# A change to a kernel

A Trainium2 kernel in Tile. Each change is traced through the code before it is run; then its result is given, and at the end why.

## The inputs

From the reference program:

~~~python
D_MODEL = 2048
BATCH = 1
SEQ = 512
DEPTH = 1
N_MIXERS = 2
GRID_W = 64
NA_HEADS = 16
NA_HEAD_DIM = D_MODEL // NA_HEADS
WIN_H = 8
WIN_W = 16
ML_PROJ_FACTOR = 2
ML_INNER = ML_PROJ_FACTOR * D_MODEL
ML_HEADS = 4
ML_HEAD_DIM = ML_INNER // ML_HEADS
ML_QKV_BLOCK = 4
ML_CONV_K = 4
ML_CHUNK = 64
MLP_HIDDEN = 4 * D_MODEL
RMS_EPS = 1e-6
LN_EPS = 1e-5
kernel_name = 'hybrid_natten_mlstm_encoder'
_drawn_inputs = setup_inputs
def setup_inputs(seed: int = 0) -> dict:
    key = jax.random.key(seed)
    ks = iter(jax.random.split(key, 32))
    nrm = lambda shape, s: jax.random.normal(next(ks), shape, jnp.float32) * s
    n_a = (DEPTH + N_MIXERS - 1) // N_MIXERS
    n_m = DEPTH // N_MIXERS
    D, I, NH = D_MODEL, ML_INNER, ML_HEADS
    f_bias = jnp.tile(jnp.linspace(3.0, 6.0, NH, dtype=jnp.float32), 2)
    return {
        'x': nrm((BATCH, SEQ, D), 1.0),
        'norm_mix': 1.0 + nrm((DEPTH, D), 0.02),
        'norm_mlp': 1.0 + nrm((DEPTH, D), 0.02),
        'na_w_qkv': nrm((n_a, D, 3 * D), D ** -0.5),
        'na_q_gain': 1.0 + nrm((n_a, NA_HEAD_DIM), 0.02),
        'na_k_gain': 1.0 + nrm((n_a, NA_HEAD_DIM), 0.02),
        'na_rel_bias': nrm((n_a, NA_HEADS, 2 * WIN_H - 1, 2 * WIN_W - 1), 0.1),
        'na_w_o': nrm((n_a, D, D), D ** -0.5),
        'ml_w_up': nrm((n_m, D, 2 * I), D ** -0.5),
        'ml_conv_w': nrm((n_m, ML_CONV_K, I), ML_CONV_K ** -0.5),
        'ml_conv_b': nrm((n_m, I), 0.02),
        'ml_w_q': nrm((n_m, I // ML_QKV_BLOCK, ML_QKV_BLOCK, ML_QKV_BLOCK), ML_QKV_BLOCK ** -0.5),
        'ml_w_k': nrm((n_m, I // ML_QKV_BLOCK, ML_QKV_BLOCK, ML_QKV_BLOCK), ML_QKV_BLOCK ** -0.5),
        'ml_w_v': nrm((n_m, I // ML_QKV_BLOCK, ML_QKV_BLOCK, ML_QKV_BLOCK), ML_QKV_BLOCK ** -0.5),
        'ml_w_ig': nrm((n_m, 3 * I, 2 * NH), (3 * I) ** -0.5),
        'ml_b_ig': nrm((n_m, 2 * NH), 0.1),
        'ml_w_fg': nrm((n_m, 3 * I, 2 * NH), (3 * I) ** -0.5),
        'ml_b_fg': f_bias[None, :] + nrm((n_m, 2 * NH), 0.1),
        'ml_out_norm': 1.0 + nrm((n_m, I), 0.02),
        'ml_skip': 1.0 + nrm((n_m, I), 0.02),
        'ml_w_down': nrm((n_m, I, D), I ** -0.5),
        'mlp_w1': nrm((DEPTH, D, MLP_HIDDEN), D ** -0.5),
        'mlp_w2': nrm((DEPTH, MLP_HIDDEN, D), MLP_HIDDEN ** -0.5),
    }
def setup_inputs(seed=0):
    import zlib
    import numpy as np
    out = dict(_drawn_inputs(seed))
    spreads = {}
    factors = {'norm_mix': 8.0,
     'norm_mlp': 8.889,
     'na_q_gain': 8.0,
     'na_k_gain': 8.0,
     'na_rel_bias': 3.809}
    for name, (base, spread) in spreads.items():
        noise = np.random.default_rng([zlib.crc32(name.encode()), seed]).standard_normal(out[name].shape)
        drawn = base * np.exp(spread * noise) if base else spread * noise
        out[name] = __import__('jax').numpy.asarray(drawn.astype(out[name].dtype))
    for name, factor in factors.items():
        out[name] = (out[name] * factor).astype(out[name].dtype)
    return out
~~~

## The kernel

This version passes the check below.

~~~python
from contextlib import ExitStack
import numpy as np
import concourse.bass as bass
import concourse.tile as tile
from concourse import mybir
from concourse.masks import make_identity
from concourse._compat import with_exitstack
F32 = mybir.dt.float32
F32R = mybir.dt.float32r
BF16 = mybir.dt.bfloat16
AF = mybir.ActivationFunctionType
ALU = mybir.AluOpType
AX = mybir.AxisListType
P = 128
T = 512
D = 2048
KT = D // P
ROWS, COLS = 8, 64
HEADS = 16
WIN_W = 16
HID = 8192
NCH = HID // D
QB = 4
NG = D // T
EPS = 1e-6
SCALE = float(P) ** -0.5
NEG = -3.0e38
KEYS = ((0, 3), (0, 1), (1, 2), (2, 3))
REACH = ((0, 1), (1, 2), (2, 3), (3, 0))
SPAN = ((0, 192, 64), (64, 320, 0), (192, 448, 0), (320, 512, 0))
WARM = 8
STEP, WAIT, PAIR = 1, 5, 3
class Unit:
    def __init__(self, name, src, act, done, kind):
        self.name, self.src, self.act, self.done, self.kind = name, src, act, done, kind
        self.n = KT // 4 if kind == "narrow" else KT
        self.raw, self.parts, self.ps = {}, {}, None
        self.load, self.before, self.after, self.lag = None, None, None, 0
@with_exitstack
def natten_mlp_kernel(ctx, tc, x_t, gains, w_qkv, bias, w_o, w1, w2, out_t):
    nc = tc.nc
    const = ctx.enter_context(tc.tile_pool(name="const", bufs=1))
    act = ctx.enter_context(tc.tile_pool(name="act", bufs=KT))
    res = ctx.enter_context(tc.tile_pool(name="res", bufs=KT))
    work = ctx.enter_context(tc.tile_pool(name="work", bufs=32))
    raw = ctx.enter_context(tc.tile_pool(name="raw", bufs=5))
    hl = ctx.enter_context(tc.tile_pool(name="hl", bufs=4))
    small = ctx.enter_context(tc.tile_pool(name="small", bufs=8))
    psum = ctx.enter_context(tc.tile_pool(name="psum", bufs=8, space=bass.MemoryType.PSUM))
    def wtile(name, dt=F32):
        return work.tile([P, T], dt, tag="w", name=name)
    def bank(name):
        return psum.tile([P, T], F32, tag="b", name=name)
    def ttile(name):
        return small.tile([P, T], F32, tag="t", name=name, bufs=2)
    def pair(in_act, name):
        if in_act:
            return (act.tile([P, T], F32R, tag="h", name=f"{name}h"), act.tile([P, T], F32R, tag="l", name=f"{name}l"))
        return wtile(f"{name}h", F32R), wtile(f"{name}l", F32R)
    def split(*args, **kwargs):
        steps = split_steps(*args, **kwargs)
        while True:
            try:
                next(steps)
            except StopIteration as end:
                return end.value
    def split_steps(src, name, in_act=False, gain=None):
        h, l = pair(in_act, name)
        if gain is None:
            nc.scalar.activation(h, src, AF.Copy)
            yield STEP
            nc.vector.tensor_tensor(out=l, in0=src, in1=h.bitcast(F32), op=ALU.subtract)
        else:
            nc.scalar.activation(h, src, AF.Copy, scale=gain)
            yield STEP
            nc.vector.scalar_tensor_tensor(out=l, in0=src, scalar=gain, in1=h.bitcast(F32),
                                           op0=ALU.mult, op1=ALU.subtract)
        return h, l
    warm = const.tile([P, T], BF16, name="warm")
    nc.vector.memset(warm, 1.0)
    ps = bank("warm")
    for _ in range(WARM):
        nc.tensor.matmul(out=ps, lhsT=warm[:, :P], rhs=warm, start=True, stop=True)
    gain = const.tile([P, 2 * KT + 2], F32, name="gain")
    nc.scalar.dma_start(out=gain, in_=gains)
    g_mix, g_mlp = gain[:, :KT], gain[:, KT:2 * KT]
    g_q, g_k = gain[:, 2 * KT:2 * KT + 1], gain[:, 2 * KT + 1:]
    nc.scalar.preload_act_table_set("natural_log_exp_and_others")
    ident = const.tile([P, P], F32, name="ident")
    make_identity(nc, ident)
    ones_r = {}
    for n in (P, D):
        tmp = ttile(f"ones_{n}")
        nc.vector.memset(tmp[:, :P], 1.0 / n)
        ones_r[n] = const.tile([P, P], F32R, name=f"ones_r_{n}")
        nc.vector.tensor_copy(out=ones_r[n], in_=tmp[:, :P])
    eps = const.tile([P, 1], F32, name="eps")
    nc.vector.memset(eps, EPS)
    side = []
    pos = [0]
    def later(lag, fn):
        side.append((pos[0] + lag, fn))
    def start(steps):
        wait = next(steps, None)
        if wait is not None:
            later(wait, lambda: start(steps))
    def run_side(until):
        while True:
            due = sorted((s for s in side if s[0] <= until), key=lambda s: s[0])
            if not due:
                return
            for s in due:
                side.remove(s)
                s[1]()
    def load_raw(u, i):
        if i % 2:
            return
        t = raw.tile([P, 2, T], F32, tag="raw", name=f"w_{u.name}_{i}")
        if u.load is not None and i == 0:
            for m in range(2):
                nc.sync.dma_start(out=t[:, m], in_=u.src[m * P:(m + 1) * P])
                u.load(m)
        elif u.kind != "narrow":
            nc.sync.dma_start(out=t, in_=u.src[i * P:(i + 2) * P].rearrange("(k p) n -> p k n", p=P))
        else:
            nc.sync.dma_start(out=t.rearrange("p a (k n) -> p (a k) n", n=P),
                              in_=u.src[i * T:(i + 2) * T].rearrange("(k p) n -> p k n", p=P))
        if u.load is not None and i:
            u.load(i)
            u.load(i + 1)
        u.raw[i], u.raw[i + 1] = t[:, 0], t[:, 1]
    def split_raw(u, i, gap):
        h = hl.tile([P, T], F32R, tag="wh", name=f"wh_{u.name}_{i}")
        l = hl.tile([P, T], F32R, tag="wl", name=f"wl_{u.name}_{i}")
        s = u.raw.pop(i)
        u.parts[i] = (h, l)
        if gap:
            nc.scalar.activation(h, s, AF.Copy)
            yield gap
        else:
            nc.vector.tensor_copy(out=h, in_=s)
        nc.vector.tensor_tensor(out=l, in0=s, in1=h.bitcast(F32), op=ALU.subtract)
    def multiply(u, i):
        if u.ps is None:
            u.ps = [bank(f"mm_{u.name}_{j}") for j in range(1 if u.kind == "narrow" else 4)]
        wh, wl = u.parts.pop(i)
        ops = []
        for n in range(4):
            c = slice(n * P, (n + 1) * P)
            k, ps = (4 * i + n, u.ps[0]) if u.kind == "narrow" else (i, u.ps[n])
            ah, al = u.act[k]
            if u.kind == "tokens":
                halves = ((ah[:, c], wh), (ah[:, c], wl), (al[:, c], wh))
            else:
                halves = ((wh[:, c], ah), (wh[:, c], al), (wl[:, c], ah))
            ops += [(ps, k, m, a, b) for m, (a, b) in enumerate(halves)]
        if pos[0] == 0:
            ops.sort(key=lambda op: op[2])
        for n, (ps, k, m, a, b) in enumerate(ops):
            nc.tensor.matmul(out=ps, lhsT=a, rhs=b, start=(k == 0 and m == 0), stop=(k == KT - 1 and m == 2))
            if n % 3 == 2:
                pos[0] += 1
                if n < 11:
                    run_side(pos[0])
    def run(chunks):
        AHEAD, LOAD = 3, 9
        loaded = prepared = 0
        for n, (u, i) in enumerate(chunks):
            while loaded < min(n + LOAD + 1, len(chunks)):
                load_raw(*chunks[loaded])
                loaded += 1
            if u.before is not None and n:
                u.before(i)
            while prepared < min(n + (AHEAD if n else 1) + 1, len(chunks)):
                start(split_raw(*chunks[prepared], 0 if prepared == 0 else 2 * STEP))
                prepared += 1
            if n == 0:
                u.before(i)
            multiply(u, i)
            if u.after is not None:
                u.after(i)
            if i == u.n - 1 and u.lag:
                later(u.lag, lambda u=u: u.done(u.ps))
            elif i == u.n - 1:
                u.done(u.ps)
            run_side(pos[0])
    rstd = const.tile([P, T], F32, name="rstd")
    def inverse_rms(sq, n, name, new):
        half = P // 2
        t = ttile(f"{name}t")
        nc.scalar.activation(t[:half], sq[half:], AF.Copy)
        yield STEP
        nc.vector.tensor_tensor(out=t[:half], in0=t[:half], in1=sq[:half], op=ALU.add)
        yield STEP
        parts = new(f"{name}s", F32R)
        nc.scalar.activation(parts[:half], t[:half], AF.Copy)
        yield STEP
        nc.vector.tensor_tensor(out=parts[half:], in0=t[:half], in1=parts[:half].bitcast(F32), op=ALU.subtract)
        yield WAIT
        ms = bank(f"ms_{name}")
        nc.tensor.matmul(out=ms, lhsT=ones_r[n], rhs=parts, start=True, stop=True)
        yield STEP
        y, r = new(f"{name}y", F32), new(f"{name}n", F32)
        nc.scalar.activation(y, ms, AF.Ln, bias=eps)
        yield STEP
        nc.scalar.activation(y, y, AF.Exp, scale=-0.5)
        yield STEP
        nc.scalar.activation(r, y, AF.Square, scale=0.5 ** 0.5)
        yield STEP
        nc.vector.scalar_tensor_tensor(out=r, in0=ms, scalar=eps, in1=r, op0=ALU.add, op1=ALU.mult)
        yield STEP
        nc.vector.scalar_tensor_tensor(out=r, in0=r, scalar=-1.5, in1=y, op0=ALU.add, op1=ALU.mult)
        yield STEP
        return r, y
    xa, xt = [], {}
    sq_sum = const.tile([P, T], F32, name="sq_sum")
    r_mix = const.tile([P, QB], F32, name="r_mix")
    def load_x(k):
        xt[k] = wtile(f"x_{k}")
        nc.sync.dma_start(out=xt[k], in_=x_t[k * P:(k + 1) * P])
    def enter_x(k):
        xa.append(split(xt[k], f"x{k}", in_act=True, gain=g_mix[:, k:k + 1]))
    def add_square(k, total, src, sq):
        nc.scalar.activation(sq if k else total, src, AF.Square)
        if k:
            nc.gpsimd.tensor_tensor(out=total, in0=total, in1=sq, op=ALU.add)
    def norm_x():
        r, _ = yield from inverse_rms(sq_sum, D, "x", wtile)
        nc.scalar.activation(rstd, r, AF.Copy, scale=-1.0)
        ps = bank("r_mix")
        for j in range(QB):
            nc.tensor.transpose(out=ps[:, j * P:(j + 1) * P], in_=rstd[:, j * P:(j + 1) * P], identity=ident)
        nc.vector.tensor_copy(out=r_mix, in_=ps[:, ::P])
    oa = [None] * HEADS
    heads_out = []
    vs = {}
    bts = {}
    def enter_head(h):
        oa[h] = split(heads_out[h], f"oa_{h}", in_act=True)
    def load_bias(h):
        if h < HEADS:
            bts[h] = wtile(f"bt_{h}")
            nc.sync.dma_start(out=bts[h], in_=bias[h])
    def v_done(g):
        def done(ps):
            vs[g] = [split(ps[j], f"v{g}_{j}", gain=r_mix[:, j:j + 1]) for j in range(QB)]
        return done
    class Head:
        def __init__(self, h):
            self.h = h
            self.p = {}
        def normed(self, which, gain, ps):
            name = f"{which}{self.h}"
            q = wtile(f"{name}r")
            nc.vector.tensor_tensor(out=q, in0=ps[0], in1=rstd, op=ALU.mult)
            yield STEP
            sq = ttile(f"{name}q")
            nc.scalar.activation(sq, q, AF.Square)
            yield STEP
            r, y = yield from inverse_rms(sq, P, name, wtile)
            cut = 64 if which == "q" else 0
            for dst, src in ((slice(cut, T), slice(0, T - cut)), (slice(0, cut), slice(T - cut, T))):
                if src.start < T:
                    nc.vector.scalar_tensor_tensor(out=y[:, dst], in0=q[:, src], scalar=gain, in1=r[:, src],
                                                   op0=ALU.mult, op1=ALU.mult)
            yield STEP
            return (yield from split_steps(y, name))
        def query(self, ps):
            self.q = yield from self.normed("q", g_q, ps)
        def attend(self, ps):
            h = self.h
            load_bias(h + 1)
            self.k = yield from self.normed("k", g_k, ps)
            yield WAIT
            start(self.scores(0))
            yield PAIR
            yield from self.scores(1)
            yield WAIT
            pt = []
            for n in range(2):
                ps = bank(f"pt_{h}_{n}")
                for i, tile_ in enumerate((2 * n, 2 * n + 1)):
                    for m, b in enumerate(REACH[tile_]):
                        key = KEYS[b].index(tile_) * P
                        nc.tensor.transpose(out=ps[:, (2 * i + m) * P:(2 * i + m + 1) * P],
                                            in_=self.p[b][:, key:key + P], identity=ident)
                pt.append(ps)
            yield STEP
            for n in range(2):
                ph, pl = yield from split_steps(pt[n], f"p{h}_{n}")
                pt += [(ph[:, :256], pl[:, :256]), (ph[:, 256:], pl[:, 256:])]
            yield WAIT
            o = bank(f"o_{h}")
            c = slice((h % 4) * P, (h % 4 + 1) * P)
            for n, (ph, pl) in enumerate(pt[2:]):
                vh, vl = (z[:, c] for z in vs[h // 4][n])
                q0, q1, off = SPAN[n]
                ph, pl, dst = ph[:, off:off + q1 - q0], pl[:, off:off + q1 - q0], o[:, q0:q1]
                for m, (a, b) in enumerate(((vh, ph), (vh, pl), (vl, ph))):
                    nc.tensor.matmul(out=dst, lhsT=a, rhs=b, start=(n + m == 0), stop=(n == 3 and m == 2),
                                     skip_group_check=True)
            yield STEP
            r = res.tile([P, T], F32, tag="r", name=f"at_{h}")
            nc.scalar.activation(r, o, AF.Copy)
            heads_out.append(r)
            if h == HEADS - 1:
                enter_head(h)
        def scores(self, n):
            h = self.h
            s = bank(f"s_{h}_{n}")
            for i in range(2):
                b = 2 * n + i
                q = [z[:, b * P:(b + 1) * P] for z in self.q]
                if b == 0:
                    k = [z.rearrange("p (n m) -> p n m", m=P)[:, 0::3, :] for z in self.k]
                else:
                    k = [z[:, (b - 1) * P:(b + 1) * P] for z in self.k]
                o = s[:, i * 256:(i + 1) * 256]
                nc.tensor.matmul(out=o, lhsT=q[0], rhs=k[0], start=True, stop=False)
                nc.tensor.matmul(out=o, lhsT=q[0], rhs=k[1], start=False, stop=False)
                nc.tensor.matmul(out=o, lhsT=q[1], rhs=k[0], start=False, stop=True)
            yield STEP
            t = wtile(f"t_{h}_{n}")
            halves = [t[:, i * 256:(i + 1) * 256] for i in range(2)]
            if n == 0:
                nc.vector.scalar_tensor_tensor(out=t, in0=s, scalar=SCALE, in1=bts[h], op0=ALU.mult, op1=ALU.add)
            else:
                bt = bts.pop(h)
                for i in range(2):
                    nc.vector.scalar_tensor_tensor(out=halves[i], in0=s[:, i * 256:(i + 1) * 256], scalar=SCALE,
                                                   in1=bt[:, 256:], op0=ALU.mult, op1=ALU.add)
            yield STEP
            st = small.tile([P, 6], F32, tag="st", name=f"st_{h}_{n}")
            nc.vector.tensor_reduce(out=st[:, 0:2], in_=t.rearrange("p (b k) -> p b k", b=2), axis=AX.X, op=ALU.max,
                                    negate=True)
            yield STEP
            for i in range(2):
                nc.scalar.activation(halves[i], halves[i], AF.Exp, bias=st[:, i:i + 1], accum_out=st[:, 2 + i:3 + i])
            yield STEP
            nc.vector.reciprocal(out=st[:, 4:6], in_=st[:, 2:4])
            for i in range(2):
                nc.vector.tensor_scalar(out=halves[i], in0=halves[i], scalar1=st[:, 4 + i:5 + i], scalar2=None,
                                        op0=ALU.mult)
                self.p[2 * n + i] = halves[i]
    def run_on(steps):
        return lambda ps: start(steps(ps))
    units = []
    for g in range(NG):
        u = Unit(f"v{g}", w_qkv[:, 2 * D + g * T:2 * D + (g + 1) * T], xa, v_done(g), "tokens")
        units.append(u)
        for h in range(4 * g, 4 * g + 4):
            hd = Head(h)
            units.append(Unit(f"q{h}", w_qkv[:, h * P:(h + 1) * P], xa, run_on(hd.query), "narrow"))
            units.append(Unit(f"k{h}", w_qkv[:, D + h * P:D + (h + 1) * P], xa, run_on(hd.attend), "narrow"))
    def enter_ahead(i):
        for k in ((0, 1) if i == 0 else (i + 1,) if i + 1 < KT else ()):
            enter_x(k)
        if i == KT // 2:
            load_bias(0)
    def squares(i):
        add_square(i, sq_sum, xt[i], xt[i])
        if i == KT - 1:
            start(norm_x())
    units[0].after = squares
    units[0].load, units[0].lag = load_x, 12 * STEP + WAIT + 2
    units[0].before = enter_ahead
    units[-1].after = lambda i: later(2, lambda: enter_head(i))
    acc, xb = [], []
    def load_residual(g):
        def before(i):
            if g == 0 and i + 4 < HEADS - 1:
                enter_head(i + 4)
            if i == 0:
                for f in range(4 * g, 4 * g + 4):
                    acc.append(res.tile([P, T], F32, tag="r", name=f"acc_{f}"))
                    nc.sync.dma_start(out=acc[f], in_=x_t[f * P:(f + 1) * P])
        return before
    def o_done(g):
        def done(ps):
            for f in range(4 * g, 4 * g + 4):
                nc.vector.tensor_tensor(out=acc[f], in0=ps[f % 4], in1=acc[f], op=ALU.add)
                xb.append(split(acc[f], f"a{f}", gain=g_mlp[:, f:f + 1]))
                add_square(f, sq_sum, acc[f], ttile(f"asq_{f}") if f else None)
            if g == NG - 1:
                start(norm_a())
        return done
    def norm_a():
        yield 8
        r, _ = yield from inverse_rms(sq_sum, D, "a", lambda name, dt: act.tile([P, T], dt, tag="h", name=name))
        nc.scalar.activation(rstd, r, AF.Copy, scale=-1.0)
    for g in range(NG):
        u = Unit(f"o{g}", w_o[:, g * T:(g + 1) * T], oa, o_done(g), "wide")
        u.before = load_residual(g)
        units.append(u)
    ha = {}
    def h_done(c):
        def done(ps):
            for s in ps:
                z = ttile(f"z_{c}_{len(ha[c])}")
                nc.vector.scalar_tensor_tensor(out=z, in0=s, scalar=0.0, in1=rstd, op0=ALU.max, op1=ALU.mult)
                nc.scalar.activation(z, z, AF.Square)
                ha[c].append(split(z, f"ha_{c}_{len(ha[c])}", in_act=True))
        return done
    def y_done(c, f0):
        def done(ps):
            for f, s in enumerate(ps, f0):
                nc.vector.tensor_tensor(out=acc[f], in0=acc[f], in1=s, op=ALU.add)
                if c == NCH - 1:
                    nc.sync.dma_start(out=out_t[f * P:(f + 1) * P], in_=acc[f])
        def last(ps):
            f = KT - 1
            for i, queue in enumerate((nc.sync, nc.scalar)):
                half = slice(i * 256, (i + 1) * 256)
                nc.vector.tensor_tensor(out=acc[f][:, half], in0=acc[f][:, half], in1=ps[0][:, half], op=ALU.add)
                queue.dma_start(out=out_t[f * P:(f + 1) * P, half], in_=acc[f][:, half])
        if c == NCH - 1 and f0 == KT - 1:
            return last
        return done
    for c in range(NCH):
        ha[c] = []
        for g in range(NG):
            col = c * D + g * T
            units.append(Unit(f"h{c}_{g}", w1[:, col:col + T], xb, h_done(c), "wide"))
        rows = slice(c * D, (c + 1) * D)
        for g in range(NG):
            if c == NCH - 1 and g == NG - 1:
                for f in range(4 * g, 4 * g + 4):
                    units.append(Unit(f"y{c}_{g}_{f}", w2[rows, f * P:(f + 1) * P], ha[c], y_done(c, f), "narrow"))
            else:
                units.append(Unit(f"y{c}_{g}", w2[rows, g * T:(g + 1) * T], ha[c], y_done(c, 4 * g), "wide"))
    run([(u, i) for u in units for i in range(u.n)])
    run_side(1 << 30)
def kernel(**inputs):
    import concourse.bacc as bacc
    from concourse.bass_utils import run_bass_kernel_spmd
    a = {k: np.asarray(v) for k, v in inputs.items()}
    rb = a["na_rel_bias"][0]
    bias = np.full((HEADS, P, 2 * 2 * P), NEG, np.float32)
    r = np.arange(ROWS)[:, None, None]
    i = np.arange(ROWS)[None, None, :]
    u = np.arange(WIN_W)[None, :, None]
    for cl in range(WIN_W):
        rows = slice(cl * ROWS, (cl + 1) * ROWS)
        first, off = (u - cl + 7, P) if cl < 8 else (u - (cl - 8) + 15, 0)
        bias[:, rows, off:off + P] = rb[:, i - r + 7 + 0 * u, first + 0 * (i + r)].reshape(HEADS, ROWS, P)
        off = 2 * P + cl * ROWS
        bias[:, rows, off:off + P] = rb[:, i - r + 7 + 0 * u, u + 7 + 0 * (i + r)].reshape(HEADS, ROWS, P)
    ins = {
        "x_t": a["x"].reshape(ROWS, COLS, D).transpose(2, 1, 0).reshape(D, T),
        "gains": np.concatenate([a["norm_mix"].reshape(KT, P), a["norm_mlp"].reshape(KT, P),
                                 a["na_q_gain"].reshape(1, P), a["na_k_gain"].reshape(1, P)]).T,
        "w_qkv": a["na_w_qkv"][0],
        "bias": bias,
        "w_o": a["na_w_o"][0],
        "w1": a["mlp_w1"][0],
        "w2": a["mlp_w2"][0],
    }
    nc = bacc.Bacc("TRN2", target_bir_lowering=False, num_devices=1)
    arrays, args = {}, []
    for name, v in ins.items():
        v = np.ascontiguousarray(v)
        arrays[f"in_{name}"] = v
        args.append(nc.dram_tensor(f"in_{name}", v.shape, mybir.dt.from_np(v.dtype), kind="ExternalInput").ap())
    out = nc.dram_tensor("out_0", (D, T), F32, kind="ExternalOutput").ap()
    with tile.TileContext(nc) as tc:
        natten_mlp_kernel(tc, *args, out)
    res = run_bass_kernel_spmd(nc, [arrays], core_ids=[0])
    y = res.results[0]["out_0"].reshape(D, COLS, ROWS).transpose(2, 1, 0)
    return np.ascontiguousarray(y).reshape(a["x"].shape)
~~~

## The check

Each version is built for the chip and then run in the instruction-level simulator with its race detector on. The run must end, and the outputs must be finite and agree with the reference within bounds. A version can fail by a data race, a semaphore race, a deadlock, NaN or inf, wrong values, a read of memory that it has not written, or a refusal by the build. The simulator fills memory that was never written with NaN and refuses most reads of bytes that still belong to an earlier tile. Tile gives a tile its slot at its first write; tiles of one tag take their slots in the order in which the code first writes them, while other ready work may be reordered; a deadlock over slots is found when the kernel is built.

## Change 1, to the kernel above

~~~diff
--- before.py
+++ after.py
@@ -25,6 +25,9 @@
 EPS = 1e-6
 SCALE = float(P) ** -0.5
 NEG = -3.0e38
+HALF = T // 2
+NB = KT // 4
+TILES, RAWS, HLS = 73, 6, 3
 KEYS = ((0, 3), (0, 1), (1, 2), (2, 3))
 REACH = ((0, 1), (1, 2), (2, 3), (3, 0))
 SPAN = ((0, 192, 64), (64, 320, 0), (192, 448, 0), (320, 512, 0))
@@ -36,26 +39,38 @@
         self.n = KT // 4 if kind == "narrow" else KT
         self.raw, self.parts, self.ps = {}, {}, None
         self.load, self.before, self.after, self.lag = None, None, None, 0
+class Pair:
+    FIRST, SECOND = (1, 5, 6, 4), (2, 3, 7)
+    BANK = {1: "x", 2: "x", 5: "z", 3: "z", 6: "y", 7: "y", 4: "w"}
+    QUARTER = {1: (0, 0), 5: (0, 1), 6: (1, 1), 4: (1, 0), 2: (1, 0), 3: (1, 1), 7: (0, 1)}
+    CHAIN = {5: 1, 6: 5, 4: 6, 7: 3}
+    def __init__(self, name, w, row, col, comb, take):
+        self.name, self.w, self.row, self.col, self.comb, self.take = name, w, row, col, comb, take
+        self.raw, self.parts, self.banks, self.after = {}, {}, {}, None
+        self.t, self.u, self.p4, self.p5 = {}, {}, {}, {}
+    def chunks(self):
+        return [(self, (m, b)) for stage in (self.FIRST, self.SECOND) for b in range(NB) for m in stage]
+    def quarter(self, m, b):
+        r, c = self.QUARTER[m]
+        r, c = self.row + (4 * b + 2 * r) * P, self.col + c * T
+        return self.w[r:r + 2 * P, c:c + T].rearrange("(k p) n -> p k n", p=P)
 @with_exitstack
 def natten_mlp_kernel(ctx, tc, x_t, gains, w_qkv, bias, w_o, w1, w2, out_t):
     nc = tc.nc
     const = ctx.enter_context(tc.tile_pool(name="const", bufs=1))
-    act = ctx.enter_context(tc.tile_pool(name="act", bufs=KT))
-    res = ctx.enter_context(tc.tile_pool(name="res", bufs=KT))
-    work = ctx.enter_context(tc.tile_pool(name="work", bufs=32))
-    raw = ctx.enter_context(tc.tile_pool(name="raw", bufs=5))
-    hl = ctx.enter_context(tc.tile_pool(name="hl", bufs=4))
+    tiles = ctx.enter_context(tc.tile_pool(name="tiles", bufs=TILES))
+    raw = ctx.enter_context(tc.tile_pool(name="raw", bufs=RAWS))
+    hl = ctx.enter_context(tc.tile_pool(name="hl", bufs=HLS))
+    dram = ctx.enter_context(tc.tile_pool(name="dram", bufs=1, space=bass.MemoryType.DRAM))
     small = ctx.enter_context(tc.tile_pool(name="small", bufs=8))
     psum = ctx.enter_context(tc.tile_pool(name="psum", bufs=8, space=bass.MemoryType.PSUM))
     def wtile(name, dt=F32):
-        return work.tile([P, T], dt, tag="w", name=name)
+        return tiles.tile([P, T], dt, tag="w", name=name)
     def bank(name):
         return psum.tile([P, T], F32, tag="b", name=name)
     def ttile(name):
-        return small.tile([P, T], F32, tag="t", name=name, bufs=2)
-    def pair(in_act, name):
-        if in_act:
-            return (act.tile([P, T], F32R, tag="h", name=f"{name}h"), act.tile([P, T], F32R, tag="l", name=f"{name}l"))
+        return wtile(name)
+    def pair(name):
         return wtile(f"{name}h", F32R), wtile(f"{name}l", F32R)
     def split(*args, **kwargs):
         steps = split_steps(*args, **kwargs)
@@ -64,8 +79,8 @@
                 next(steps)
             except StopIteration as end:
                 return end.value
-    def split_steps(src, name, in_act=False, gain=None):
-        h, l = pair(in_act, name)
+    def split_steps(src, name, gain=None):
+        h, l = pair(name)
         if gain is None:
             nc.scalar.activation(h, src, AF.Copy)
             yield STEP
@@ -113,6 +128,10 @@
                 side.remove(s)
                 s[1]()
     def load_raw(u, i):
+        if isinstance(u, Pair):
+            t = u.raw[i] = raw.tile([P, 2, T], F32, tag="raw", name=f"w_{u.name}_{i[0]}")
+            nc.sync.dma_start(out=t, in_=u.quarter(*i))
+            return
         if i % 2:
             return
         t = raw.tile([P, 2, T], F32, tag="raw", name=f"w_{u.name}_{i}")
@@ -128,18 +147,77 @@
         if u.load is not None and i:
             u.load(i)
             u.load(i + 1)
-        u.raw[i], u.raw[i + 1] = t[:, 0], t[:, 1]
-    def split_raw(u, i, gap):
-        h = hl.tile([P, T], F32R, tag="wh", name=f"wh_{u.name}_{i}")
-        l = hl.tile([P, T], F32R, tag="wl", name=f"wl_{u.name}_{i}")
-        s = u.raw.pop(i)
-        u.parts[i] = (h, l)
-        if gap:
+        u.raw[i] = t
+    def split_raw(u, i, first):
+        if not isinstance(u, Pair) and i % 2:
+            return
+        name = f"{u.name}_{i[0] if isinstance(u, Pair) else i}"
+        s = u.raw[i]
+        if isinstance(u, Pair):
+            m, b = i
+            if m in u.CHAIN:
+                nc.vector.tensor_tensor(out=s, in0=s, in1=u.raw[u.CHAIN[m], b], op=ALU.add)
+                yield STEP
+        h = hl.tile([P, 2, T], F32R, tag="wh", name=f"wh_{name}")
+        l = hl.tile([P, 2, T], F32R, tag="wl", name=f"wl_{name}")
+        if isinstance(u, Pair):
+            u.parts[i] = (h, l)
+        else:
+            u.parts[i], u.parts[i + 1] = (h[:, 0], l[:, 0]), (h[:, 1], l[:, 1])
+        if first:
+            nc.vector.tensor_copy(out=h[:, 0], in_=s[:, 0])
+            nc.vector.tensor_tensor(out=l[:, 0], in0=s[:, 0], in1=h[:, 0].bitcast(F32), op=ALU.subtract)
+            nc.scalar.activation(h[:, 1], s[:, 1], AF.Copy)
+            nc.vector.tensor_tensor(out=l[:, 1], in0=s[:, 1], in1=h[:, 1].bitcast(F32), op=ALU.subtract)
+        else:
             nc.scalar.activation(h, s, AF.Copy)
-            yield gap
-        else:
-            nc.vector.tensor_copy(out=h, in_=s)
-        nc.vector.tensor_tensor(out=l, in0=s, in1=h.bitcast(F32), op=ALU.subtract)
+            yield 2 * STEP
+            nc.vector.tensor_tensor(out=l, in0=s, in1=h.bitcast(F32), op=ALU.subtract)
+    def multiply_pair(u, i):
+        m, b = i
+        x = u.BANK[m]
+        if x not in u.banks:
+            u.banks[x] = [bank(f"{x}_{u.name}_{j}") for j in range(2)]
+        wh, wl = u.parts.pop(i)
+        ah, al = u.comb[b][m]
+        for k in range(2):
+            for j in range(2):
+                c = slice(k * HALF + j * P, k * HALF + (j + 1) * P)
+                for n, (a, w) in enumerate(((ah, wh), (ah, wl), (al, wh))):
+                    nc.tensor.matmul(out=u.banks[x][j], lhsT=a[:, c], rhs=w[:, k],
+                                     start=(m in u.FIRST and b + k + n == 0), stop=(b == NB - 1 and k == 1 and n == 2),
+                                     skip_group_check=True)
+                pos[0] += 1
+                if 2 * k + j < 3:
+                    run_side(pos[0])
+        if b == NB - 1:
+            start(evict(u, m))
+        if u.after is not None:
+            u.after(m, b)
+        run_side(pos[0])
+    def evict(u, m):
+        x, n = u.banks[u.BANK[m]], u.name
+        for j in range(2):
+            if m == 1:
+                u.t[j] = wtile(f"t_{n}_{j}")
+                nc.scalar.activation(u.t[j], x[j], AF.Copy)
+            elif m == 5:
+                u.p5[j] = wtile(f"p5_{n}_{j}")
+                nc.vector.tensor_tensor(out=u.p5[j], in0=u.t[j], in1=x[j], op=ALU.subtract)
+            elif m == 6:
+                u.u[j] = wtile(f"u_{n}_{j}")
+                nc.vector.tensor_tensor(out=u.u[j], in0=x[j], in1=u.t[j], op=ALU.subtract)
+            elif m == 4:
+                u.p4[j] = u.t[j]
+                nc.vector.tensor_tensor(out=u.p4[j], in0=x[j], in1=u.t[j], op=ALU.subtract)
+            elif m == 2:
+                u.take(j, 0, x[j], None)
+            elif m == 3:
+                u.take(j, 1, x[j], u.u[j])
+            else:
+                u.take(2 + j, 0, x[j], u.p4[j])
+                u.take(2 + j, 1, x[j], u.p5[j], True)
+            yield STEP
     def multiply(u, i):
         if u.ps is None:
             u.ps = [bank(f"mm_{u.name}_{j}") for j in range(1 if u.kind == "narrow" else 4)]
@@ -163,17 +241,20 @@
                 if n < 11:
                     run_side(pos[0])
     def run(chunks):
-        AHEAD, LOAD = 3, 9
         loaded = prepared = 0
         for n, (u, i) in enumerate(chunks):
-            while loaded < min(n + LOAD + 1, len(chunks)):
+            while loaded < len(chunks) and loaded <= n + (4 if isinstance(chunks[loaded][0], Pair) else 9):
                 load_raw(*chunks[loaded])
                 loaded += 1
-            if u.before is not None and n:
+            if not isinstance(u, Pair) and u.before is not None and n:
                 u.before(i)
-            while prepared < min(n + (AHEAD if n else 1) + 1, len(chunks)):
-                start(split_raw(*chunks[prepared], 0 if prepared == 0 else 2 * STEP))
+            while prepared < len(chunks) and prepared <= n + (
+                    1 if n == 0 else 2 if isinstance(chunks[prepared][0], Pair) else 3):
+                start(split_raw(*chunks[prepared], prepared == 0))
                 prepared += 1
+            if isinstance(u, Pair):
+                multiply_pair(u, i)
+                continue
             if n == 0:
                 u.before(i)
             multiply(u, i)
@@ -184,7 +265,7 @@
             elif i == u.n - 1:
                 u.done(u.ps)
             run_side(pos[0])
-    rstd = const.tile([P, T], F32, name="rstd")
+    rstd = wtile("rstd")
     def inverse_rms(sq, n, name, new):
         half = P // 2
         t = ttile(f"{name}t")
@@ -213,13 +294,13 @@
         yield STEP
         return r, y
     xa, xt = [], {}
-    sq_sum = const.tile([P, T], F32, name="sq_sum")
+    sq_sum = wtile("sq_sum")
     r_mix = const.tile([P, QB], F32, name="r_mix")
     def load_x(k):
         xt[k] = wtile(f"x_{k}")
         nc.sync.dma_start(out=xt[k], in_=x_t[k * P:(k + 1) * P])
     def enter_x(k):
-        xa.append(split(xt[k], f"x{k}", in_act=True, gain=g_mix[:, k:k + 1]))
+        xa.append(split(xt[k], f"x{k}", gain=g_mix[:, k:k + 1]))
     def add_square(k, total, src, sq):
         nc.scalar.activation(sq if k else total, src, AF.Square)
         if k:
@@ -236,7 +317,7 @@
     vs = {}
     bts = {}
     def enter_head(h):
-        oa[h] = split(heads_out[h], f"oa_{h}", in_act=True)
+        oa[h] = split(heads_out[h], f"oa_{h}")
     def load_bias(h):
         if h < HEADS:
             bts[h] = wtile(f"bt_{h}")
@@ -300,7 +381,7 @@
                     nc.tensor.matmul(out=dst, lhsT=a, rhs=b, start=(n + m == 0), stop=(n == 3 and m == 2),
                                      skip_group_check=True)
             yield STEP
-            r = res.tile([P, T], F32, tag="r", name=f"at_{h}")
+            r = wtile(f"at_{h}")
             nc.scalar.activation(r, o, AF.Copy)
             heads_out.append(r)
             if h == HEADS - 1:
@@ -365,70 +446,194 @@
     units[0].load, units[0].lag = load_x, 12 * STEP + WAIT + 2
     units[0].before = enter_ahead
     units[-1].after = lambda i: later(2, lambda: enter_head(i))
-    acc, xb = [], []
+    acc = []
+    x1_t = [dram.tile([T, T], F32, name=f"x1_{g}", tag=f"x1_{g}") for g in range(NG)]
+    xc = [{} for _ in range(NB)]
+    sq_a = wtile("sq_a")
+    def parts_of(dst, m, src, name):
+        h, l = pair(name)
+        view = lambda z: z.rearrange("p (k n) -> p k n", k=2)
+        nc.scalar.activation(view(h), src, AF.Copy)
+        yield STEP
+        nc.vector.tensor_tensor(out=view(l), in0=src, in1=view(h).bitcast(F32), op=ALU.subtract)
+        dst[m] = (h, l)
+        yield STEP
+    def left_sides(dst, xa_, xb_, name, first, second, held):
+        a11, a21, a12, a22 = (z[:, :, c:c + HALF] for z in (xa_, xb_) for c in (0, HALF))
+        def new(what):
+            return wtile(f"{what}_{name}").rearrange("p (k n) -> p k n", k=2)
+        if first:
+            s1, s2, s4 = new("s1"), new("s2"), new("s4")
+            nc.vector.tensor_tensor(out=s1, in0=a22, in1=a21, op=ALU.subtract)
+            yield STEP
+            yield from parts_of(dst, 1, a11, f"a1_{name}")
+            nc.vector.tensor_tensor(out=s2, in0=a11, in1=s1, op=ALU.subtract)
+            yield STEP
+            yield from parts_of(dst, 5, s1, f"a5_{name}")
+            nc.vector.tensor_tensor(out=s4, in0=a12, in1=s2, op=ALU.subtract)
+            yield STEP
+            yield from parts_of(dst, 6, s2, f"a6_{name}")
+            yield from parts_of(dst, 4, a22, f"a4_{name}")
+            held[name] = s4
+        if second:
+            yield from parts_of(dst, 2, a12, f"a2_{name}")
+            s3 = new("s3")
+            nc.vector.scalar_tensor_tensor(out=s3, in0=a11, scalar=-1.0, in1=a21, op0=ALU.mult, op1=ALU.subtract)
+            yield from parts_of(dst, 3, held.pop(name), f"a3_{name}")
+            yield from parts_of(dst, 7, s3, f"a7_{name}")
     def load_residual(g):
         def before(i):
             if g == 0 and i + 4 < HEADS - 1:
                 enter_head(i + 4)
             if i == 0:
                 for f in range(4 * g, 4 * g + 4):
-                    acc.append(res.tile([P, T], F32, tag="r", name=f"acc_{f}"))
+                    acc.append(wtile(f"acc_{f}"))
                     nc.sync.dma_start(out=acc[f], in_=x_t[f * P:(f + 1) * P])
         return before
+    def two(name):
+        return raw.tile([P, 2, T], F32, tag="two", name=name, bufs=2)
+    def enter_acc(g):
+        yield (36 if g == 2 else 0) + STEP
+        xa_, xb_ = two(f"xa_{g}"), two(f"xb_{g}")
+        for i, dst in enumerate((xa_[:, 0], xa_[:, 1], xb_[:, 0], xb_[:, 1])):
+            f = 4 * g + i
+            nc.scalar.activation(dst, acc[f], AF.Copy, scale=g_mlp[:, f:f + 1])
+            yield STEP
+        yield from left_sides(xc[g], xa_, xb_, f"x{g}", True, True, {})
     def o_done(g):
         def done(ps):
-            for f in range(4 * g, 4 * g + 4):
-                nc.vector.tensor_tensor(out=acc[f], in0=ps[f % 4], in1=acc[f], op=ALU.add)
-                xb.append(split(acc[f], f"a{f}", gain=g_mlp[:, f:f + 1]))
-                add_square(f, sq_sum, acc[f], ttile(f"asq_{f}") if f else None)
-            if g == NG - 1:
-                start(norm_a())
+            for i, f in enumerate(range(4 * g, 4 * g + 4)):
+                nc.vector.tensor_tensor(out=acc[f], in0=ps[i], in1=acc[f], op=ALU.add)
+                nc.gpsimd.dma_start(out=x1_t[g][i * P:(i + 1) * P], in_=acc[f])
+                add_square(f, sq_a, acc[f], ttile(f"asq_{f}") if f else None)
+            start(enter_acc(g))
         return done
+    r_a = const.tile([P, QB], F32, name="r_a")
     def norm_a():
-        yield 8
-        r, _ = yield from inverse_rms(sq_sum, D, "a", lambda name, dt: act.tile([P, T], dt, tag="h", name=name))
-        nc.scalar.activation(rstd, r, AF.Copy, scale=-1.0)
+        r, _ = yield from inverse_rms(sq_a, D, "a", wtile)
+        ps = bank("r_a")
+        for j in range(QB):
+            nc.tensor.transpose(out=ps[:, j * P:(j + 1) * P], in_=r[:, j * P:(j + 1) * P], identity=ident)
+        yield STEP
+        nc.vector.tensor_scalar(out=r_a, in0=ps[:, ::P], scalar1=-1.0, scalar2=None, op0=ALU.mult)
     for g in range(NG):
         u = Unit(f"o{g}", w_o[:, g * T:(g + 1) * T], oa, o_done(g), "wide")
         u.before = load_residual(g)
         units.append(u)
-    ha = {}
-    def h_done(c):
-        def done(ps):
-            for s in ps:
-                z = ttile(f"z_{c}_{len(ha[c])}")
-                nc.vector.scalar_tensor_tensor(out=z, in0=s, scalar=0.0, in1=rstd, op0=ALU.max, op1=ALU.mult)
-                nc.scalar.activation(z, z, AF.Square)
-                ha[c].append(split(z, f"ha_{c}_{len(ha[c])}", in_act=True))
-        return done
-    def y_done(c, f0):
-        def done(ps):
-            for f, s in enumerate(ps, f0):
-                nc.vector.tensor_tensor(out=acc[f], in0=acc[f], in1=s, op=ALU.add)
-                if c == NCH - 1:
-                    nc.sync.dma_start(out=out_t[f * P:(f + 1) * P], in_=acc[f])
-        def last(ps):
-            f = KT - 1
-            for i, queue in enumerate((nc.sync, nc.scalar)):
-                half = slice(i * 256, (i + 1) * 256)
-                nc.vector.tensor_tensor(out=acc[f][:, half], in0=acc[f][:, half], in1=ps[0][:, half], op=ALU.add)
-                queue.dma_start(out=out_t[f * P:(f + 1) * P, half], in_=acc[f][:, half])
-        if c == NCH - 1 and f0 == KT - 1:
-            return last
-        return done
+    chunks = [(u, i) for u in units for i in range(u.n)]
+    FP = HID // (2 * T)
+    z_t = [dram.tile([2 * T, T], F32, name=f"z_{i}", tag=f"z_{i}") for i in range(FP)]
+    y_sum = {(c, n): dram.tile([P, T], F32, name=f"y_{c}_{n}", tag=f"y_{c}_{n}") for c in range(QB) for n in range(NG)}
+    windows = []
+    def turned(src, name, func, dst):
+        def task():
+            ps = bank(name)
+            for j in range(4):
+                nc.tensor.transpose(out=ps[:, j * P:(j + 1) * P], in_=src(j), identity=ident)
+            def leave():
+                t = wtile(f"{name}s")
+                nc.scalar.activation(t, ps, func)
+                nc.gpsimd.dma_start(out=dst, in_=t)
+            later(STEP, leave)
+        return task
+    def join(src, add, minus):
+        if minus:
+            nc.vector.tensor_tensor(out=add, in0=add, in1=src, op=ALU.subtract)
+        else:
+            nc.vector.tensor_tensor(out=add, in0=src, in1=add, op=ALU.add)
+        return add
+    def take_hidden(p):
+        zs = {}
+        def take(c, half, src, add, minus=False):
+            if add is None:
+                t = wtile(f"z_{p}_{c}_{half}")
+            else:
+                t = join(src, add, minus)
+                src = t
+            nc.scalar.activation(t, src, AF.Relu, scale=r_a[:, c:c + 1])
+            zs[c, half] = t
+            if len(zs) == 8:
+                for n in range(8):
+                    cols = slice((n % 4) * P, (n % 4 + 1) * P)
+                    windows.append(turned(lambda j, n=n, cols=cols: zs[j, n // 4][:, cols], f"zt_{p}_{n}",
+                                          AF.Square, z_t[p][n * P:(n + 1) * P]))
+        return take
+    def turn_residual(g):
+        xs = [two(f"x1_{g}_{i}") for i in range(2)]
+        for i, t in enumerate(xs):
+            nc.sync.dma_start(out=t, in_=x1_t[g][2 * i * P:2 * (i + 1) * P].rearrange("(k p) n -> p k n", p=P))
+        for c in range(QB):
+            windows.append(turned(lambda j, c=c: xs[j // 2][:, j % 2, c * P:(c + 1) * P], f"x1t_{g}_{c}", AF.Copy,
+                                  y_sum[c, g]))
+    def take_out(p, last):
+        ys = {}
+        def prefetch():
+            for c in range(QB):
+                for half in range(2):
+                    ys[c, half] = wtile(f"ys_{p}_{c}_{half}")
+                    nc.sync.dma_start(out=ys[c, half], in_=y_sum[c, 2 * p + half])
+        def take(c, half, src, add, minus=False):
+            rows, cols = slice(c * P, (c + 1) * P), slice((2 * p + half) * T, (2 * p + half + 1) * T)
+            if add is not None:
+                if last:
+                    nc.vector.tensor_tensor(out=add, in0=add, in1=ys[c, half], op=ALU.add)
+                t = join(src, add, minus)
+            elif last:
+                t = join(src, ys[c, half], False)
+            else:
+                t = wtile(f"c_{p}_{c}_{half}")
+                nc.scalar.activation(t, src, AF.Copy)
+            if last:
+                nc.sync.dma_start(out=out_t[rows, cols], in_=t)
+            else:
+                nc.gpsimd.dma_start(out=y_sum[c, 2 * p + half], in_=t, accum_op=ALU.add)
+        return take, prefetch
+    def window():
+        if windows:
+            windows.pop(0)()
+    def pass_on(dst, block):
+        held, two_ = {}, {}
+        def after(m, b):
+            name = f"z{block}_{b}"
+            if m in (1, 2):
+                two_[b] = two(f"xa_{name}_{m}"), two(f"xb_{name}_{m}")
+                for i, t in enumerate(two_[b]):
+                    row = (4 * b + 2 * i) * P
+                    src = z_t[2 * block + row // (2 * T)][row % (2 * T):row % (2 * T) + 2 * P]
+                    nc.sync.dma_start(out=t, in_=src.rearrange("(k p) n -> p k n", p=P))
+            elif m in (4, 7):
+                start(left_sides(dst[b], *two_[b], name, m == 4, m == 7, held))
+        return after
+    pairs, comb = [], xc
+    for p in range(FP):
+        u = Pair(f"h{p}", w1, 0, 2 * p * T, comb, take_hidden(p))
+        pairs.append(u)
+    zc = [[{} for _ in range(NB)] for _ in range(NCH)]
     for c in range(NCH):
-        ha[c] = []
-        for g in range(NG):
-            col = c * D + g * T
-            units.append(Unit(f"h{c}_{g}", w1[:, col:col + T], xb, h_done(c), "wide"))
-        rows = slice(c * D, (c + 1) * D)
-        for g in range(NG):
-            if c == NCH - 1 and g == NG - 1:
-                for f in range(4 * g, 4 * g + 4):
-                    units.append(Unit(f"y{c}_{g}_{f}", w2[rows, f * P:(f + 1) * P], ha[c], y_done(c, f), "narrow"))
-            else:
-                units.append(Unit(f"y{c}_{g}", w2[rows, g * T:(g + 1) * T], ha[c], y_done(c, 4 * g), "wide"))
-    run([(u, i) for u in units for i in range(u.n)])
+        for p in range(2):
+            take, prefetch = take_out(p, c == NCH - 1)
+            u = Pair(f"y{c}_{p}", w2, c * D, 2 * p * T, zc[c], take)
+            u.prefetch = prefetch if c == NCH - 1 else None
+            pairs.append(u)
+    for n, u in enumerate(pairs):
+        hand = None
+        if n >= FP - 1 and (n - FP + 1) % 2 == 0 and n < len(pairs) - 1:
+            block = (n - FP + 1) // 2
+            hand = pass_on(zc[block], block)
+        def after(m, b, n=n, u=u, hand=hand):
+            if m == 1 and b == 0 and 1 <= n <= NG:
+                later(STEP, lambda: turn_residual(n - 1))
+            if m in u.SECOND:
+                if n == 0 and m == 2 and b == 0:
+                    start(norm_a())
+                window()
+            if m == 4 and b == NB - 1 and n >= FP and u.prefetch is not None:
+                u.prefetch()
+            if hand is not None:
+                hand(m, b)
+        u.after = after
+        chunks += u.chunks()
+    run(chunks)
     run_side(1 << 30)
 def kernel(**inputs):
     import concourse.bacc as bacc
@@ -461,9 +666,9 @@
         v = np.ascontiguousarray(v)
         arrays[f"in_{name}"] = v
         args.append(nc.dram_tensor(f"in_{name}", v.shape, mybir.dt.from_np(v.dtype), kind="ExternalInput").ap())
-    out = nc.dram_tensor("out_0", (D, T), F32, kind="ExternalOutput").ap()
+    out = nc.dram_tensor("out_0", (T, D), F32, kind="ExternalOutput").ap()
     with tile.TileContext(nc) as tc:
         natten_mlp_kernel(tc, *args, out)
     res = run_bass_kernel_spmd(nc, [arrays], core_ids=[0])
-    y = res.results[0]["out_0"].reshape(D, COLS, ROWS).transpose(2, 1, 0)
+    y = res.results[0]["out_0"].reshape(COLS, ROWS, D).transpose(1, 0, 2)
     return np.ascontiguousarray(y).reshape(a["x"].shape)
~~~

### Trace

1. The diff, in order.
   - Constants `TILES, RAWS, HLS = 73, 6, 3`, and class `Pair` (seven-product schedule).
   - Pools: act, res, work and small "t" merge into tag "w", 73 slots. Tag "raw" gets 6 × 4 KiB, "wh"/"wl" 3 × 4 KiB, "two" 2 × 4 KiB. DRAM tiles are added.
   - `load_raw`/`split_raw` work on `[P,2,T]`. `multiply_pair` and `evict` use banks x, z, y, w.
   - `run` lookahead becomes 4 loads and 2 splits for pairs.
   - `rstd` and `sq_sum` move to "w", and `sq_a` is new there.
   - `left_sides`, `enter_acc`, `norm_a`, `turned`, `take_hidden`, `take_out`, `pass_on` are new. The output becomes (T, D).

2. Space, in bytes per partition: w 73×2048=149504, raw 24576, two 8192, wh+wl 24576, sum 206848. Const: warm 1024, gain 160, ident 512, ones 1024, three small tiles 96, giving 2816. st is 256. Total 209920. The Trainium skill gives about 208 KiB usable, so about 2,900 remain.

3. Is the algebra right? Let A=[a b; c d], B=[e f; g h]. `a11, a21, a12, a22` run over feature half, then token half, so a21=c and a12=b. s1=d−c, s2=a−d+c, s4=b−a+d−c, s3=−a−c. `CHAIN` gives e+f, e+f+h, e+f+g+h for 5, 6, 4, and f+h for 7.
   - x: P1+P2=ae+bg.
   - z+u: P5+P3+P6−P1. P5+P6=a(e+f)+(a−d+c)h; adding P3 gives ae+af+bh; less P1, af+bh.
   - y+p4: P6+P7+P4−P1=ce+dg.
   - p5−y: P1−P5−P6−P7=cf+dh, which `join(..., True)` computes.
   All four quadrants agree.

4. Accumulation flags. `start=(m in u.FIRST and b + k + n == 0)` fires once per bank, each bank being a whole 2 KiB. m=2, 3, 7 continue in x, z, y with start False after m=1, 5, 6. By the skill's PSUM page the stop flag changes nothing and bits stay set, so they add. `evict` reads P1, P5, P6 between the stages, before the second stage adds onto them; Tile orders readers and writers.

5. Banks. FIRST holds 2+2+2+2=8. After m=4 is evicted w frees two; in SECOND `ms_a`, `r_a` and one transpose per chunk use them, each leaving one position later. In the next pair, x, z, y and w between them take the banks freed by m=2, m=3 and m=7 and the two freed by m=4. No ninth live bank appears.

6. Raw chain and hl. At chunk n, loads reach n+4 and splits n+2. m=5 adds raw[1,b] in place before its own split; m=6 then reads that sum, which nothing later alters. `parts` is set one position later, read eight later. hl holds n, n+1, n+2: three slots. In units the live pairs at n=3 are 2, 4, 6: three slots.

7. Can tag "w" run out in attention? Near k15: xa 32, rstd 1, vs 8, fourteen heads less three entered plus six split tiles 17, sum 58, with head temporaries near 10. At the o2/o3 border: oa 32, xc0 and xc1 28, sq_a 1, acc 8..11 and 12..15 8, sum 69, with asq tiles passing. `enter_acc(2)` waits 37 positions, so about nine oa pairs (18 tiles) are gone before its 17 tiles start. This closes.

8. The hidden stage: xc 56, zs of the previous pair 8, t/p5/u 6 (p4 reuses t), a staging tile: about 71 or 72. Windows: 8, or 12 in pairs 1 to 4, against 12 SECOND chunks, so each queue drains in one pair.

9. Pair 7 hands over to zc[0]: does it deadlock? Each finished b frees 8 FIRST tiles and takes 8, plus a held s4. At SECOND position 0: old 24, new 24, s4 3, zs 8, t/p5/u 6 = 65. s1, a1, s2, a5, s4, a6, a4 would bring 74 at position 10, but (2,0) and (3,0) have freed four by then. After (7,0): old 18, new 32, held 4, zs 8, 6 = 68; a2 2, s3 1, a3 2 gives 73 at position 15. Before a7, s4, the (2,1) pair and four `zs` tiles free 7; a7's two and a staging tile give 69. It fits exactly. Only instructions emitted earlier must free slots, so no wait points forward.

10. Tag "two" in the same pair. The load after (1,b+1) comes at +4 positions, while `left_sides` of b reads a22 until +10. That load waits there for its slot, and at worst the sync queue waits behind it. Does anything before +10 need a later sync load? Chunk (6,b+1) starts at +8 and splits up to its n+2, whose load was issued at (1,b+1), ahead of the stalled DMA. The cycle does not close. In SECOND, `left_sides` started after (7,b) last reads "two" at +2, before the load after (2,b+1); the load after (2,0) still meets the reads of b=3 until +10, as in FIRST.

11. DRAM data. z_t[p] is written in pair p+1's SECOND. Block 0 at pair 7 reads z_t 0, 1; block 3 at pair 13 reads 6, 7, written by pair 8. y_sum is first written from x1 in pairs 1–4, accumulated in pairs 8–13 by gpsimd DMAs, and prefetched in 14 and 15. Tracked tiles supply the waits the skill demands around accumulating DMAs, and gpsimd is the queue it names for accumulate.

12. r_a. `norm_a` starts after the first SECOND chunk of pair 0 and ends about 17 positions later; its first reader comes after (2,3), nine chunks on. r is negative and `scalar1=-1.0` restores the sign; Relu then Square matches the old order. `ps[:, ::P]` gives one column per token block, indexed by c.

13. Operands: `join` has one PSUM input; gpsimd touches no PSUM; transposes are fp32 with fp32 identity. `ys` adds precede the subtraction for p5. Output (T, D) rows are column-major tokens, and `reshape(COLS, ROWS, D).transpose(1, 0, 2)` undoes that.

14. Forecast: no fault found. The riskiest place is the 73-slot peak in pair 7 with the "two" reload. Releases by (2,0) and (2,1), emitted before the next first writes, and the four-chunk load lead close it. The remaining risk is a slot miscount ending in a deadlock.

Verdict before the run: it passes the check (chance of passing: 77 in 100).

### Result

The version passed the check. It also gave the right result on a Trainium2 chip.

## Why change 1 passed

A near version deadlocked:

~~~text
DeadlockException: Deadlock detected!
Tile u_h1_1_7386 (needed by I-7387, InstTensorTensor from kernel.py::209) is waiting for a slot of tag 'w' of pool 'tiles' (bufs=73); all of that tag's slots are held by a1_x0h_5551, a1_x0l_5552, a1_x1h_5865, a1_x1l_5866, a1_x2h_6307, a1_x2l_6308, a1_x3h_6491, a1_x3l_6492, a2_x0h_5605, a2_x0l_5606, a2_x1h_5919, a2_x1l_5920, a2_x2h_6361, a2_x2l_6362, a2_x3h_6557, a2_x3l_6558, a3_x0h_5617, a3_x0l_5618, a3_x1h_5931, a3_x1l_5932, a3_x2h_6375, a3_x2l_6376, a3_x3h_6575, a3_x3l_6576, a4_x0h_5595, a4_x0l_5596, a4_x1h_5909, a4_x1l_5910, a4_x2h_6351, a4_x2l_6352, a4_x3h_6546, a4_x3l_6547, a5_x0h_5565, a [cut]
[cut]
~~~

From that version to this one (the hunks that bear on the fault; 3 others are left out):

~~~diff
--- before.py
+++ after.py
@@ -204,20 +204,18 @@
             elif m == 5:
                 u.p5[j] = wtile(f"p5_{n}_{j}")
-                nc.scalar.activation(u.p5[j], x[j], AF.Copy, scale=-1.0)
+                nc.vector.tensor_tensor(out=u.p5[j], in0=u.t[j], in1=x[j], op=ALU.subtract)
             elif m == 6:
                 u.u[j] = wtile(f"u_{n}_{j}")
                 nc.vector.tensor_tensor(out=u.u[j], in0=x[j], in1=u.t[j], op=ALU.subtract)
             elif m == 4:
-                u.p4[j] = wtile(f"p4_{n}_{j}")
-                nc.scalar.activation(u.p4[j], x[j], AF.Copy)
+                u.p4[j] = u.t[j]
+                nc.vector.tensor_tensor(out=u.p4[j], in0=x[j], in1=u.t[j], op=ALU.subtract)
             elif m == 2:
                 u.take(j, 0, x[j], None)
             elif m == 3:
-                u.take(j, 1, x[j], u.u.pop(j))
+                u.take(j, 1, x[j], u.u[j])
             else:
-                v = u.t.pop(j)
-                nc.vector.tensor_tensor(out=v, in0=x[j], in1=v, op=ALU.subtract)
-                u.take(2 + j, 0, u.p4.pop(j), v)
-                u.take(2 + j, 1, u.p5.pop(j), v, ALU.subtract)
+                u.take(2 + j, 0, x[j], u.p4[j])
+                u.take(2 + j, 1, x[j], u.p5[j], True)
             yield STEP
     def multiply(u, i):
@@ -556,14 +556,13 @@
                 for n in range(8):
                     cols = slice((n % 4) * P, (n % 4 + 1) * P)
-                    windows.append(turned(lambda j, n=n, cols=cols: zs[j, n // 4][:, cols], None, f"zt_{p}_{n}",
+                    windows.append(turned(lambda j, n=n, cols=cols: zs[j, n // 4][:, cols], f"zt_{p}_{n}",
                                           AF.Square, z_t[p][n * P:(n + 1) * P]))
         return take
     def turn_residual(g):
-        xs = []
-        for i in range(4):
-            xs.append(wtile(f"x1_{g}_{i}"))
-            nc.sync.dma_start(out=xs[i], in_=x1_t[g][i * P:(i + 1) * P])
+        xs = [two(f"x1_{g}_{i}") for i in range(2)]
+        for i, t in enumerate(xs):
+            nc.sync.dma_start(out=t, in_=x1_t[g][2 * i * P:2 * (i + 1) * P].rearrange("(k p) n -> p k n", p=P))
         for c in range(QB):
-            windows.append(turned(lambda j, c=c: xs[j][:, c * P:(c + 1) * P], None, f"x1t_{g}_{c}", AF.Copy,
+            windows.append(turned(lambda j, c=c: xs[j // 2][:, j % 2, c * P:(c + 1) * P], f"x1t_{g}_{c}", AF.Copy,
                                   y_sum[c, g]))
     def take_out(p, last):
~~~

The tightest spot is tag "w" while a hidden pair runs. `xc` keeps four blocks of seven high/low pairs, 56 slots, until h7. The eight `zs` tiles of the pair before are read only by the `turned` tasks, which `window()` pops after SECOND chunks. In h1's FIRST, `u.t`, `u.p5` and `u.u` add six: 56 + 8 + 6 = 70 of 73.

The near version's `turn_residual` also took four "w" tiles, `xs.append(wtile(f"x1_{g}_{i}"))`, early in h1, and these too are read only by windows. Then 56 + 8 + 4 + 2 (t) + 2 (p5) + 1 (first u) = 73, and the second u finds no slot. The message names exactly `u_h1_1` in tag 'w'; its holder list is cut, so the full tally is likely rather than shown. The slots it needs come free only after windows whose staging tiles are first written later in the same tag.

Here `xs = [two(f"x1_{g}_{i}") for i in range(2)]` moves those bytes to tag "two", idle in pairs 1 to 4. `u.p4[j] = u.t[j]` saves two further slots at m=4, after the point of the deadlock. The deciding rule, first writes of a tag in code order over a fixed slot count, is the stated rule of Tile, and the message fits it.

The trace in hindsight. The forecast was right. Step 8 decided it: it counted 56 `xc`, eight `zs` and six t/p5/u tiles with `p4` on `t`, and saw that the windows drain within one pair. The near run broke in that very stage, at h1. Step 9's pair 7 sums (65, 74 before releases, 68, 73) recount, and the pass settles step 14's doubt about a slot miscount. Step 3's products recount.

Step 12 is false in "ends about 17 positions later": `inverse_rms` yields nine STEP and one WAIT of 5, which is 14, and `norm_a` one more, so 15; the first reader is still 36 positions on. Step 7 is false in "its 17 tiles": `left_sides` first writes 18 tiles of tag "w", fourteen parts and s1, s2, s4 and s3; s1 and s2 are released on the way, so the conclusion stands. Step 5 is false for `ms_a` in "each leaving one position later": `inverse_rms` still reads `ms` four positions after its matmul, which does no harm because pair 0 has no windows. Step 1 is false in calling `norm_a` new: the kernel before had one, and the diff rewrites it. No step rested on left-out lines.

To carry over. When several pools are merged into one tag of fixed slots, add up every live tile at each stage, counting those whose only readers come later in the code than the next first write of that tag.
